# A change to a kernel

A Trainium2 kernel in raw Bass. Each change is traced through the code before it is run; then its result is given, and at the end why.

## The inputs

From the reference program:

~~~python
D_MODEL = 1024
BATCH = 1
SEQ = 512
DEPTH = 2
PLE_DIM = 256
D_FF = 2816
HEAD_DIM = 64
QBLK = 128
NUM_BUCKETS = 32
MAX_DISTANCE = 128
NEG = -1e30
FORCE = 1e6
EPS = 1e-6
NSA_HEADS = 6
NSA_KV_HEADS = 2
NSA_GROUP = NSA_HEADS // NSA_KV_HEADS
CMP_BLOCK = 32
CMP_STRIDE = 16
CMP_HIDDEN = 256
SLC_BLOCK = 64
N_SELECT = 16
WINDOW = 512
DIFF_HEADS = 4
DIFF_QK_DIM = HEAD_DIM // 2
HGRN_HEADS = 6
HGRN_KEY_DIM = 64
HGRN_VAL_DIM = 64
HGRN_CHUNK = 64
NSA_WIDTH = NSA_HEADS * HEAD_DIM
KV_WIDTH = NSA_KV_HEADS * HEAD_DIM
DIFF_WIDTH = DIFF_HEADS * HEAD_DIM
HGRN_WIDTH = HGRN_HEADS * HGRN_VAL_DIM
HGRN_KEY_WIDTH = HGRN_HEADS * HGRN_KEY_DIM
MIX_WIDTH = NSA_WIDTH + DIFF_WIDTH + HGRN_WIDTH
N_BIAS_HEADS = NSA_HEADS + DIFF_HEADS
IN_SIZES = (NSA_WIDTH, KV_WIDTH, KV_WIDTH, KV_WIDTH, KV_WIDTH, KV_WIDTH, KV_WIDTH, NSA_HEADS * 3,
            DIFF_WIDTH, DIFF_WIDTH, DIFF_WIDTH,
            HGRN_KEY_WIDTH, HGRN_KEY_WIDTH, HGRN_WIDTH, HGRN_WIDTH)
~~~

The reference program's inputs, by name, type and shape:

~~~text
x: float32 [1, 512, 1024]
p: float32 [2, 1, 512, 256]
rel_bias: float32 [32, 10]
hgrn_lb_logits: float32 [2, 384]
ffn1_norm: float32 [2, 1024]
ffn1_w_gate: float32 [2, 1024, 2816]
ffn1_w_up: float32 [2, 1024, 2816]
ffn1_w_down: float32 [2, 2816, 1024]
mix_norm: float32 [2, 1024]
w_in: float32 [2, 1024, 3474]
w_out: float32 [2, 1024, 1024]
nsa_q_norm: float32 [2, 64]
nsa_k_norm: float32 [2, 3, 64]
nsa_cmp_pos: float32 [2, 2, 32, 64]
nsa_cmp_w1: float32 [2, 2, 2048, 256]
nsa_cmp_w2: float32 [2, 2, 256, 64]
diff_q_norm: float32 [2, 32]
diff_k_norm: float32 [2, 32]
diff_lambda: float32 [2, 4, 32]
diff_subln: float32 [2, 64]
hgrn_out_norm: float32 [2, 64]
ffn2_norm: float32 [2, 1024]
ffn2_w_gate: float32 [2, 1024, 2816]
ffn2_w_up: float32 [2, 1024, 2816]
ffn2_w_down: float32 [2, 2816, 1024]
ple_norm: float32 [2, 1024]
ple_w_gate: float32 [2, 1024, 1024]
ple_w_proj: float32 [2, 256, 1024]
ple_post_norm: float32 [2, 1024]
~~~

## The kernel

This version passes the check below. Parts that the changes do not touch are left out, as marked.

~~~python
import math
from contextlib import ExitStack
import numpy as np
import concourse.bass as bass
from concourse import mybir
from concourse.alu_op_type import AluOpType as ALU
ACT = mybir.ActivationFunctionType
AX = mybir.AxisListType
F32 = mybir.dt.float32
F32R = mybir.dt.float32r
U32 = mybir.dt.uint32
P = 128
D_MODEL, SEQ, DEPTH, PLE_DIM, D_FF = 1024, 512, 2, 256, 2816
HEAD = 64
# ... lines 15 to 18 left out
CMP_BLOCK, CMP_STRIDE, CMP_HIDDEN = 32, 16, 256
NCMP = SEQ // CMP_STRIDE - 1
CPAD = 32
PAIRS = CMP_BLOCK // 2
DIFF_HEADS, DIFF_QK = 4, 32
HGRN_HEADS = 6
KT = D_MODEL // P
FT = D_FF // P
QT = SEQ // P
THIRDS = ((0, 8), (8, 15), (15, 22))
BIAS_HEADS = NSA_HEADS + DIFF_HEADS
LINE = P + SEQ
WIDE = KT * P
SLOTS = 3
AHEAD = 2
LEVELS = 9
# ... lines 35 to 53 left out
for _name, _n in (("gq", 1), ("gdq", 1), ("gsub", 1), ("nlam", 1), ("lam2", 64), ("e", 8),
                  ("max", 3), ("tot", 3), ("rec", 3), ("lb", 6), ("lc", 6), ("li", 6), ("ab", 6), ("rt", 4),
                  ("nm", 16), ("sum", 16), ("coef", 16), ("t01", 3), ("cmax", 24), ("csum", 24), ("ccoef", 24)):
    SMALL[_name] = (_at, _n)
    _at += _n
NSMALL = _at
TILES = ["ck", "cv", "hf0", "hf1", "hf2", "hq0", "hq1", "hq2", "sk", "wk", "nq0", "nq1", "nq2", "dk0", "dk1", "dq0",
# ... lines 61 to 74 stand in the diff
CMP_PART_AT = {0: 2, 1: 3, 2: 3, 3: 4, 4: 5, 5: 6, 6: 7, 7: 8}
def chunk_order():
    order = []
# ... lines 78 to 86 stand in the diff
            order += [(name + "_gate", ft), (name + "_up", ft)]
        for dt in range(KT):
            order += [(name + "_down", dt, third) for third in range(3)]
    order += [("ple_proj", h) for h in range(2)]
    order += [("ple_gate", dt) for dt in range(KT)]
    return order
CHUNKS = chunk_order()
CHUNK = {key: n for n, key in enumerate(CHUNKS)}
# ... lines 95 to 110 left out
class Counts:
    def __init__(self, nc, ctx, known):
        self.nc, self.ctx, self.known, self.layer = nc, ctx, known, 0
        self.sems, self.n, self.seen, self.bank, self.frees, self.slot = {}, {}, {}, {}, {}, {}
# ... lines 115 to 120 left out
    def tick(self, kind, *key, frees=None, layer=None):
        key = (self.layer if layer is None else layer, *key)
        self.n[kind] = self.n.get(kind, 0) + 1
        assert (kind, *key) not in self.seen, (kind, *key)
        self.seen[(kind, *key)] = self.n[kind]
        if frees is not None:
            content = (self.layer, frees)
            assert content not in self.frees, content
            self.frees[content] = (kind, *key)
        return self.sem(kind), 1
    def done(self, kind, *key, layer=None):
        if not self.known:
            return self.sem(kind), 1
        return self.sem(kind), self.known["seen"][(kind, self.layer if layer is None else layer, *key)]
# ... lines 135 to 139 left out
    def facts(self):
        return {"kinds": sorted(k for k in self.sems if k != "any"), "seen": self.seen, "frees": self.frees,
                "bank": self.bank, "slot": self.slot}
def layers(nc, a, known):
    nc.disable_value_cache = True
    ctx = ExitStack()
    with ctx:
        def sem(name):
            return ctx.enter_context(nc.semaphore(name))
        place = {"at": 16512}
        def sb(name, shape, dt=F32):
            size = int(np.prod(shape[1:])) * 4
            t = nc.alloc_sbuf_tensor_at(name, shape, dt, offset=place["at"])
# ... lines 153 to 156 left out
        xh, xl = sb("xh", [P, KT, SEQ], F32R), sb("xl", [P, KT, SEQ], F32R)
        raw = sb("raw", [P, SLOTS, WIDE])
        wh, wl = sb("wh", [P, SLOTS, WIDE], F32R), sb("wl", [P, SLOTS, WIDE], F32R)
        const = sb("const", [P, NCONST])
        lmask = sb("lmask", [P, 7, P])
        cols, ends = sb("cols", [P, NCOLS]), sb("ends", [P, DEPTH, len(ENDS) * KT])
        small = sb("small", [P, NSMALL])
# ... lines 164 to 172 stand in the diff
        rb2 = sb("rb2", [P, SEQ])
        pg = sb("pg", [P, 2, SEQ])
        place["at"] = region
        mixed = sb("mixed", [P, KT, SEQ])
        gates = sb("gates", [P, QT, 18])
# ... lines 178 to 183 left out
        vv = sb("vv", [P, QT, 4, P])
# ... lines 185 to 208 left out
        hv = sb("hv", [P, QT, 3, P])
# ... lines 210 to 234 left out
        def sm(name, k=0, n=1):
            at = SMALL[name][0] + k
            return small[:, at:at + n]
# ... lines 238 to 251 left out
        tick, done, freed = counts.tick, counts.done, counts.freed
        def bank_of(content):
            if not known:
                return main[0]
            which, n = known["bank"][(counts.layer, content)]
            return (main, side)[which][n % 4]
# ... lines 258 to 272 left out
        with nc.Block() as block:
# ... lines 274 to 337 left out
            def _(pe):
                turn, held = {0: 0, 1: 0, 2: 0}, {}
                def take(content, which=1, at=None):
                    if which == 2:
                        which, at = SHARED[turn[2] % len(SHARED)]
                        turn[2] += 1
                    elif at is None:
                        at = turn[which] % 4
                        turn[which] += 1
                    if (which, at) in held:
                        layer, old = held[which, at]
                        pe.wait_ge(*freed(old, layer=layer))
                    held[which, at] = (counts.layer, content)
                    counts.bank[(counts.layer, content)] = (which, at)
                    return (main, side)[which][at]
                def three(out, lh, ll, rh, rl, start, stop, **kw):
                    nc.tensor.matmul(out, lh, rh, start=start, stop=False, **kw)
                    nc.tensor.matmul(out, lh, rl, start=False, stop=False, **kw)
                    return nc.tensor.matmul(out, ll, rh, start=False, stop=stop, **kw)
                def chunk(key):
                    c, n = counts.layer * NCHUNKS + CHUNK[key], chunk_width(key)
                    pe.wait_ge(*done("weights_lo", c, layer="all"))
                    return wh[:, c % SLOTS, 0:n], wl[:, c % SLOTS, 0:n]
# ... lines 361 to 376 left out
                def head_squares(name, blocks, n=SEQ, which=1):
                    out = take(("head_squares", name), which)
                    pe.wait_ge(*done("head_sq", name))
                    nc.tensor.matmul(out[:, 0:n], const_(blocks), zs[:, slot_of(name) % 2, 0:n], start=True,
                                     stop=True).then_inc(*tick("head_squares", name))
# ... lines 382 to 435 left out
                def level(p, lev):
# ... lines 437 to 443 left out
                    if lev < 7:
                        parts = [(t * P, t * P, t * P, P) for t in range(QT)]
                    elif lev == 7:
                        parts = [(t * P, 2 * t * P, (2 * t + 1) * P, P) for t in range(2)]
                    else:
                        parts = [(2 * t * P, t * P, 2 * P, 2 * P) for t in range(2)]
                    for n, (o, s, t, w) in enumerate(parts):
                        for hh in range(2):
# ... lines 452 to 454 left out
                            mm = nc.tensor.matmul(outs[hh][:, o:o + w], first[:, s:s + P], second[:, t:t + w],
                                                  start=True, stop=True)
                            if n == len(parts) - 1:
                                mm.then_inc(*(tick("hgrn_scores", g, hh) if lev >= 0 else tick("hgrn_same", p, hh)))
                def hgrn_values(p):
# ... lines 460 to 462 left out
                    for j in range(QT):
                        for hh in range(2):
                            rows = slice(HEAD * hh, HEAD * hh + HEAD)
                            mm = nc.tensor.matmul(out[rows, j * P:(j + 1) * P], hv[:, j, p, rows],
                                                  sdiag[:, hh, j * P:(j + 1) * P], start=(j == 0),
                                                  stop=False, skip_group_check=True)
                        for hh in range(2):
                            if j < QT - 1:
                                rows = slice(HEAD * hh, HEAD * hh + HEAD)
                                o = (0, 3, 5)[j] * P
                                mm = nc.tensor.matmul(out[rows, (j + 1) * P:SEQ], hv[:, j, p, rows],
# ... lines 474 to 492 stand in the diff
                    kv = k // 4
                    if k % 4 == 0:
                        hidden[kv] = take(("hidden", kv))
                        pe.wait_ge(*done("windows", kv))
                    pe.wait_ge(w1_in[k % W1_SLOTS], 16 * (counts.layer * W1_LOADS[k % W1_SLOTS] + k // W1_SLOTS + 1))
                    for m in range(4 * (k % 4), 4 * (k % 4) + 4):
                        mm = nc.tensor.matmul(hidden[kv][0:n2, 0:CMP_HIDDEN], w2c[:, m, :],
                                              w1[:, k % W1_SLOTS, m % 4, :],
                                              start=(m == 0), stop=(m == PAIRS - 1))
                    mm.then_inc(*tick("cmp_part", k))
                def cmp_turn(kv):
                    out = take(("hiddenT", kv))
                    pe.wait_ge(*done("cmp_gelu", kv))
                    for k in range(2):
                        mm = nc.tensor.transpose(out[:, k * n2:(k + 1) * n2], hid[0:n2, k * P:(k + 1) * P],
                                                 const_("ident")[0:n2, 0:n2])
                    mm.then_inc(*tick("cmp_turned", kv))
                def cmp_make(kv):
# ... lines 511 to 513 left out
                    for g in range(2):
                        for k in range(2):
                            pad = w2p[:, kv, k, 1 - g:3 - g, :].rearrange("p a d -> p (a d)")
                            part = hidT[:, k, g * NCMP:(g + 1) * NCMP]
                            if kv == 0:
                                mm = nc.tensor.matmul(out[:, CPAD * g:CPAD * g + NCMP], pad, part,
                                                      start=(k == 0), stop=(k == 1))
                            else:
                                mm = nc.tensor.matmul(out[CPAD * g:CPAD * g + NCMP, 0:P], part, pad,
# ... lines 523 to 540 left out
                def compressed_scores():
                    pe.wait_ge(*done("kc"))
                    pe.wait_ge(*done("normed", "nq2", 0))
                    for part, rs in enumerate(((0, 1), (2,))):
                        out = take(("cmp_scores", part))
                        for n, (r, i) in enumerate((r, i) for r in rs for i in range(QT)):
                            mm = nc.tensor.matmul(out[:, n * 2 * CPAD:(n + 1) * 2 * CPAD],
                                                  q[:, r, i * P:(i + 1) * P], kc[:], start=True, stop=True)
                        mm.then_inc(*tick("cmp_scores", part))
                def turn_compressed():
                    pe.wait_ge(*done("cmp_probs"))
                    for r in range(3):
                        out = take(("cmp_turn", r))
                        for i in range(QT):
                            mm = nc.tensor.transpose(out[0:2 * CPAD, i * P:(i + 1) * P], cp[:, r * QT + i, :],
                                                     const_("ident"))
                        mm.then_inc(*tick("cmp_probsT", r))
# ... lines 558 to 576 left out
                def transposes(u):
                    for part, js in enumerate(((0,), (1,), (2, 3))):
                        for g in range(2 if u < NSA_HEADS else 1):
# ... lines 580 to 582 left out
                            for j in js:
                                for i in range(j, QT):
                                    at = row0(i) + j * P
                                    mm = nc.tensor.transpose(out[:, to:to + P], probs[u % 2][g][:, at:at + P],
# ... lines 587 to 590 left out
                def values(u):
                    if u < NSA_HEADS:
# ... lines 593 to 599 left out
                        for j in range(QT):
                            for g in range(NSA_KV):
                                rows = slice(HEAD * g, HEAD * g + HEAD)
                                pe.wait_ge(*freed(("t", u, g, min(j, 2))))
                                mm = nc.tensor.matmul(outs[r][rows, j * P:SEQ], vv[:, j, b, rows],
                                                      probsT[g][:, col0(j):col0(j + 1)], start=False,
                                                      stop=False, skip_group_check=True)
                    else:
                        d = u - NSA_HEADS
                        t = d // 2
                        if d % 2 == 0:
                            outs[3 + t] = take(("diff", t), 0, 2 * ((3 + t) % 2))
                        rows = slice(HEAD * (d % 2), HEAD * (d % 2) + HEAD)
                        for j in range(QT):
                            pe.wait_ge(*freed(("t", u, 0, min(j, 2))))
                            mm = nc.tensor.matmul(outs[3 + t][rows, j * P:SEQ], vv[:, j, 2 + t, rows],
                                                  dpT[:, col0(j):col0(j + 1)], start=(j == 0), stop=False,
# ... lines 617 to 623 stand in the diff
                        if dt == 0:
                            pe.wait_ge(*done("x_lo", "mixed", k))
                        w = slice(n * P, (n + 1) * P)
                        mm = three(out[:], h[:, w], l[:, w], xh[:, k, :], xl[:, k, :], n == 0, n == len(EARLY) - 1)
                    mm.then_inc(*tick("product", ("wout_early", dt)))
                def attention():
# ... lines 630 to 635 stand in the diff
                        if u + 1 < MAPS:
                            scores(u + 1, 0)
                            scores(u + 1, 1)
                        if u:
                            values(u - 1)
                        if u + 1 < MAPS:
                            scores(u + 1, 2)
                        if u in TILE_AT:
                            from_x((TILE_AT[u],), at=1)
                        for dt in OUT_AT.get(u, ()):
                            out_early(dt)
                        if TILE_AT.get(u - 1) in NORMED:
                            head_squares(TILE_AT[u - 1], "sum32", which=2)
# ... lines 649 to 657 stand in the diff
                        key = ("wout_late", dt // 4)
                        if dt % 4 == 0:
                            h, l = chunk(key)
                        for n, k in enumerate(LATE):
# ... lines 662 to 665 left out
                            mm = three(out[:], h[:, w], l[:, w], xh[:, k, :], xl[:, k, :], n == 0, n == 1)
                        mm.then_inc(*(tick("product", key) if dt % 4 == 3 else tick("product", key, dt % 4)))
# ... lines 668 to 697 left out
            def _(act):
                at = {"hi": 0, "logs": False}
                def log_tables():
                    if not at["logs"]:
                        nc.scalar.preload_act_table_set("natural_log_exp_and_others")
                        at["logs"] = True
                def split(upto):
                    upto = min(counts.layer * NCHUNKS + upto, len(EVERY) - 1)
                    while at["hi"] <= upto:
                        c = at["hi"]
                        n = chunk_width(EVERY[c][1])
                        act.wait_ge(raw_full[c % SLOTS], 16 * (c // SLOTS + 1))
                        if c >= SLOTS:
                            before, key = EVERY[c - SLOTS]
                            act.wait_ge(*done("product", key, layer=before))
                        nc.scalar.activation(wh[:, c % SLOTS, 0:n], raw[:, c % SLOTS, 0:n],
                                             ACT.Copy).then_inc(*tick("weights_hi", c, layer="all"))
                        at["hi"] += 1
# ... lines 716 to 735 left out
                def head_square(name, operand, n=SEQ):
                    k = len(norm_order)
                    if k >= 2:
                        act.wait_ge(*done("head_squares", norm_order[k - 2]))
                    norm_order.append(name)
                    counts.slot[(counts.layer, name)] = k
                    nc.scalar.activation(zs[:, k % 2, 0:n], operand, ACT.Square).then_inc(*tick("head_sq", name))
                def head_factor(name, width, n=SEQ):
                    log_tables()
                    key = ("head_squares", name)
                    k = norm_order.index(name)
                    out = rn[k % 2][:, 0:n]
                    act.wait_ge(*done(*key))
                    if k >= 2:
                        act.wait_ge(*done(*NORM_READER[norm_order[k - 2]]))
                    nc.scalar.activation(out, bank_of(key)[:, 0:n], ACT.Ln, bias=const_("eps"),
                                         scale=1.0 / width).then_inc(*tick("head_ln", name, frees=key))
                    act.wait_ge(*done("head_ln", name))
                    nc.scalar.activation(out, out, ACT.Exp, scale=-0.5).then_inc(*tick("head_factor", name))
                def ffn(name, nxt, gain):
                    for ft in range(FT + 1):
# ... lines 757 to 774 left out
                        if name == "ffn1" and ft == 1:
                            act.wait_ge(*done("exponents"))
                            nc.scalar.activation(sm("e", 0, 8), sm("e", 0, 8),
                                                 ACT.Exp).then_inc(*tick("exponentials"))
# ... lines 779 to 787 left out
                def project(group, step):
                    names = GROUP_OF[group]
                    if step < len(names):
# ... lines 791 to 794 left out
                        if name in NORMED:
                            act.wait_ge(*done("scaled", name))
                            head_square(name, z[:, Z_SLOT[name], :])
                    else:
                        split(CHUNK[("nat" + group, step - len(names))] + AHEAD)
# ... lines 800 to 827 stand in the diff
                        act.wait_ge(*done("log_forget", p - 1))
                    f = hf[:, p, :]
                    act.wait_ge(*done("scaled", f"hf{p}"))
                    nc.scalar.activation(ta[:], f, ACT.Abs).then_inc(*tick("forget", p, 0))
                    act.wait_ge(*done("forget", p, 0))
                    nc.scalar.activation(ta[:], ta[:], ACT.Exp, scale=-1.0).then_inc(*tick("forget", p, 1))
# ... lines 834 to 839 left out
                    nc.scalar.activation(tb[:], tb[:], ACT.Exp, scale=-1.0).then_inc(*tick("forget", p, 4))
# ... lines 841 to 844 left out
                    nc.scalar.activation(f, f, ACT.Exp).then_inc(*tick("forget", p, 6))
                def decay(g):
                    p, lev = g // LEVELS, g % LEVELS
                    e = ev[:, g % 2, :]
                    if lev < 7:
                        act.wait_ge(*done("exponent", g, 1))
                        nc.scalar.activation(e, e, ACT.Exp).then_inc(*tick("decay", p, lev))
# ... lines 852 to 859 left out
                    for t in range(QT):
                        ts = slice(t * P, (t + 1) * P)
                        if t in before:
                            ins = nc.scalar.activation(e[:, ts], c[:, ts], ACT.Exp, bias=before[t],
                                                       scale=-1.0)
# ... lines 865 to 867 left out
                def far_scores(p, lev):
                    parts = ((0, 0, 1), (5, 1, 2)) if lev == 7 else ((1, 0, 2), (3, 2, 4))
                    for hh in range(2):
                        key = ("h", p, lev, hh)
                        act.wait_ge(*done("hgrn_scores", p * LEVELS + lev, hh))
                        if p:
                            act.wait_ge(*done("hgrn_values", p - 1))
                        else:
                            act.wait_ge(*done("log_forget", 2))
                        for n, (to, lo, hi) in enumerate(parts):
                            nc.scalar.activation(
                                soff[:, hh, to * P:(to + hi - lo) * P], bank_of(key)[:, lo * P:hi * P],
                                ACT.Copy).then_inc(*tick("far_scores", p, lev, hh, n,
                                                         frees=key if n else None))
# ... lines 882 to 908 stand in the diff
                    hgrn_square(2)
                def load_w1(k):
                    act.dma_start(w1[:, k % W1_SLOTS], a["cmp_w1"][counts.layer, k // 4, k % 4]).then_inc(
                        w1_in[k % W1_SLOTS], 16)
                def load_compression():
                    act.wait_ge(*done("product", ("ffn1_down", KT - 1, 2)))
# ... lines 915 to 918 left out
                def shift_pairs(kv):
                    act.wait_ge(*done("scaled", ("ck", "cv")[kv]))
# ... lines 921 to 964 left out
                def turned(u, parts):
                    for g, part in parts:
# ... lines 967 to 971 left out
                        nc.scalar.activation(to[:, col0(a):col0(b)],
                                             bank_of(("t", u, g, part))[:, 0:col0(b) - col0(a)],
                                             ACT.Copy).then_inc(*tick("probsT_a", u, g, part,
                                                                      frees=("t", u, g, part)))
                def attention():
                    act.dma_start(biasB[:], bias_lines(NSA_HEADS, DIFF_HEADS)).then_inc(bias_in[1], 16)
                    for u in range(MAPS + 1):
                        if u >= 3 and u % 2 == 1 and u < NSA_HEADS + 2:
                            r = (u - 3) // 2
                            act.wait_ge(*done("values_used", 2 * r + 1))
                            nc.scalar.activation(mixed[:, r, :], bank_of(("nsa", r))[:],
                                                 ACT.Copy).then_inc(*tick("mixed", r, frees=("nsa", r)))
# ... lines 984 to 996 left out
                        if TILE_AT.get(u - 2) in NORMED:
                            head_factor(TILE_AT[u - 2], DIFF_QK)
                        if u in TILE_AT:
                            split(CHUNK[(TILE_AT[u],)] + AHEAD)
                        if u:
                            turned(u - 1, ACT_TURNS[u - 1 < NSA_HEADS])
# ... lines 1003 to 1029 stand in the diff
                        if dt % 4 == 0:
                            split(CHUNK[("wout_late", dt // 4)] + AHEAD)
                        act.wait_ge(*done("x_new", "out", dt))
                        if dt in EARLY:
                            split_x("ffn2", "ffn2", dt)
                        square("ffn2", dt, x[:, dt, :])
                        if dt == EARLY[-2]:
                            act.wait_ge(*done("product", ("wout_late", 1)))
                            for k in LATE:
                                split_x("ffn2", "ffn2", k)
                def mixed_hi(k):
                    act.wait_ge(*done(*MIXED[k]))
                    nc.scalar.activation(xh[:, k, :], mixed[:, k, :], ACT.Copy).then_inc(*tick("x_hi", "mixed", k))
# ... lines 1043 to 1046 left out
                for layer in range(DEPTH):
# ... lines 1048 to 1051 left out
                    if layer:
                        act.wait_ge(*done("product", ("ple_gate", KT - 1), layer=layer - 1))
# ... lines 1054 to 1092 left out
            def _(dve):
                at = {"lo": 0}
                def split(upto):
                    upto = min(counts.layer * NCHUNKS + upto, len(EVERY) - 1)
                    while at["lo"] <= upto:
                        c = at["lo"]
                        n = chunk_width(EVERY[c][1])
                        dve.wait_ge(*done("weights_hi", c, layer="all"))
                        nc.vector.tensor_tensor(wl[:, c % SLOTS, 0:n], raw[:, c % SLOTS, 0:n],
                                                wh[:, c % SLOTS, 0:n], ALU.subtract).then_inc(
                                                    *tick("weights_lo", c, layer="all"))
                        at["lo"] += 1
# ... lines 1105 to 1210 left out
                def scaled(name, out):
                    dve.wait_ge(*done("product", (name,)))
                    nc.vector.tensor_tensor(out, bank_of((name,))[:], rb[:],
                                            ALU.mult).then_inc(*tick("scaled", name, frees=(name,)))
# ... lines 1215 to 1248 left out
                            nc.vector.tensor_copy(sm("rt", 0, 4), bank_of("turned")[:, 0:SEQ:P]).then_inc(
                                *tick("factor_turned", frees="turned"))
# ... lines 1251 to 1295 left out
                def keep(p, lev):
                    V = nc.vector
                    for hh in range(2):
# ... lines 1299 to 1301 left out
                        if lev < 0:
                            dve.wait_ge(*done("hgrn_same", p, hh))
                            if p:
                                dve.wait_ge(*done("hgrn_values", p - 1))
                            eye = const_("ident")[:, None, :].broadcast_to([P, QT, P])
                            ins = V.tensor_tensor(out, src, eye, ALU.mult)
                        else:
                            dve.wait_ge(*done("hgrn_scores", p * LEVELS + lev, hh))
# ... lines 1310 to 1313 left out
                        ins.then_inc(*tick("near_scores", p, lev, hh, frees=key))
                def branch_gates():
                    V = nc.vector
                    dve.wait_ge(*done("gate_exp"))
# ... lines 1318 to 1321 left out
                def hgrn():
                    for p in range(3):
                        for lev in range(-1, LEVELS):
                            g = p * LEVELS + lev
                            if lev >= 0:
# ... lines 1327 to 1338 stand in the diff
                                compressed_probs()
                def out_norm(key, tile, gain, kind, n):
                    dve.wait_ge(*done("head_factor", key))
                    nc.vector.scalar_tensor_tensor(out=mixed[:, tile, :], in0=bank_of(key)[:], scalar=gain,
# ... lines 1343 to 1356 left out
                def cmp_hidden(kv):
# ... lines 1358 to 1360 left out
                    nc.vector.tensor_copy(hidT[:].rearrange("p k n -> p (k n)"),
                                          bank_of(("hiddenT", kv))[:, 0:2 * n2]).then_inc(
# ... lines 1363 to 1406 left out
                def compressed_scores():
                    V = nc.vector
                    mask = const_("cmask")
                    for part, (r0, nr) in enumerate(((0, 2), (2, 1))):
                        dve.wait_ge(*done("cmp_scores", part))
                        w = QT * 2 * CPAD
                        V.tensor_tensor(cp[:, r0 * QT:(r0 + nr) * QT, :].rearrange("p (r i) n -> p r (i n)", r=nr),
                                        bank_of(("cmp_scores", part))[:, 0:nr * w].rearrange(
                                            "p (r n) -> p r n", r=nr),
                                        mask[:, None, :].broadcast_to([P, nr, w]), ALU.add).then_inc(
                                            *tick("cmp_masked", part, frees=("cmp_scores", part)))
                    flat = cp[:].rearrange("p a (g n) -> p (a g) n", g=2)
                    dve.wait_ge(*done("cmp_masked", 1))
                    link(V.tensor_reduce(sm("cmax", 0, 24), flat, AX.X, ALU.max))
                    V.tensor_tensor(flat, flat, sm("cmax", 0, 24)[:, :, None].broadcast_to([P, 24, CPAD]),
                                    ALU.subtract).then_inc(*tick("cmp_minus_max"))
# ... lines 1423 to 1491 left out
                def attention():
                    V = nc.vector
                    for u in range(MAPS + 1):
# ... lines 1495 to 1499 left out
                        if u == 0:
                            out_norm(("hgrn", 2), 7, col("hout"), "hgrn_out", 2)
                        if u - 1 in TILE_AT:
                            scaled(TILE_AT[u - 1], z[:, Z_SLOT[TILE_AT[u - 1]], :])
                        if u in TILE_AT:
# ... lines 1505 to 1531 stand in the diff
                    dve.wait_ge(*done("product", ("wout_early", dt)))
                    nc.vector.tensor_tensor(x[:, dt, :], bank_of(("wout_early", dt))[:], x[:, dt, :],
                                            ALU.add).then_inc(*tick("x_part", dt, frees=("wout_early", dt)))
                def products_out():
                    for dt in range(KT):
# ... lines 1537 to 1539 left out
                        dve.wait_ge(*(done("product", key) if d == 3 else done("product", key, d)))
                        dve.wait_ge(*done("x_part", dt))
                        nc.vector.tensor_tensor(x[:, dt, :], bank_of(("wout", dt))[:], x[:, dt, :],
                                                ALU.add).then_inc(*tick("x_new", "out", dt, frees=("wout", dt)))
# ... lines 1544 to 1551 left out
                def mixed_lo(k):
                    dve.wait_ge(*done("x_hi", "mixed", k))
                    nc.vector.tensor_tensor(xl[:, k, :], mixed[:, k, :], xh[:, k, :],
                                            ALU.subtract).then_inc(*tick("x_lo", "mixed", k))
# ... lines 1556 to 1620 left out
        at, n = CONST[name]
# ... lines 1622 to 1636 left out
    distance = SEQ - 1 - np.arange(LINE)
# ... lines 1638 to 1641 left out
    for lev in range(7):
# ... lines 1643 to 1662 left out
    parts = {**cut, "nq": nq}
# ... lines 1664 to 1669 left out
    for group, list_ in (("C", ("hi", "ng")), ("A", ("sv", "wv", "dv"))):
# ... lines 1671 to 1714 left out
~~~

## The check

Each version is built for the chip and then run in the instruction-level simulator with its race detector on. The run must end, and the outputs must be finite and agree with the reference within bounds. A version can fail by a data race, a semaphore race, a deadlock, NaN or inf, wrong values, a read of memory that it has not written, or a refusal by the build. The simulator fills memory that was never written with NaN and refuses most reads of bytes that still belong to an earlier tile.

## Change 1, to the kernel above

~~~diff
--- before.py
+++ after.py
@@ -61,14 +61,31 @@
          "dq1", "hg0", "hg1", "hg2"]
 NORMED = ["sk", "wk", "nq0", "nq1", "nq2", "dk0", "dk1", "dq0", "dq1"]
 Z_SLOT = {name: n % 3 for n, name in enumerate(TILES[8:])}
-GROUP_OF = {"C": TILES[0:8], "A": TILES[8:13], "B": TILES[13:20]}
+GROUP_OF = {"C": TILES[0:8], "A": ["nq0", "nq1", "nq2", "sk", "wk", "dk0", "dk1"],
+            "B": ["dq0", "dq1", "hg0", "hg1", "hg2"]}
 NAT = {"C": 402, "A": 512}
-STEPS = {"C": 12, "A": 9}
-BESIDE_HGRN = {(0, 1): 0, (0, 4): 1, (0, 8): 2, (1, 1): 3, (1, 5): 4, (2, 0): 5, (2, 2): 6, (2, 5): 7, (2, 8): 8}
+STEPS = {"C": 12}
+NAT_SLOTS = 8
+FIRST_SLOT, LAST_SLOT = 9, 26
+def slot_parts():
+    names, n = GROUP_OF["A"][:-1], LAST_SLOT - FIRST_SLOT + 1
+    units = [(name, k) for name in names for k in range(KT)]
+    parts, last = {}, {}
+    for s in range(n):
+        for name, k in units[len(units) * s // n:len(units) * (s + 1) // n]:
+            parts.setdefault(FIRST_SLOT + s, {}).setdefault(name, []).append(k)
+            last[name] = FIRST_SLOT + s
+    for s, ks in ((27, [0, 1]), (28, [2, 3]), (29, [4, 5])):
+        parts[s] = {GROUP_OF["A"][-1]: ks}
+    return parts, last
+PARTS, LAST_PART = slot_parts()
+def tiles_after(slot, distance):
+    return [name for name in GROUP_OF["A"][:-1] if LAST_PART[name] + distance == slot]
 MAPS = NSA_HEADS + DIFF_HEADS
-TILE_AT = {u: name for u, name in enumerate(TILES[13:20])}
-OUT_AT = {9: (0, 1), 10: (2, 3)}
+TILE_AT = {-1: GROUP_OF["A"][-1], **{u: name for u, name in enumerate(GROUP_OF["B"])}}
+OUT_AT = {8: (0, 1), 9: (2, 3), 10: (4, 5)}
 EARLY, LATE = (0, 1, 2, 5, 6, 7), (3, 4)
+MIXED_AT = {6: (0, 1), 7: (2, 5, 6, 7)}
 SHARED = ((1, 0), (1, 1), (1, 2), (1, 3), (0, 3))
 W1_SLOTS = 3
 W1_LOADS = [len(range(b, 8, W1_SLOTS)) for b in range(W1_SLOTS)]
@@ -78,9 +95,9 @@
     for name in ("ffn1", "mix", "ffn2"):
         if name == "mix":
             for group in "CAB":
-                order += [(tile,) for tile in GROUP_OF[group]]
-                if group in NAT:
-                    order += [("nat" + group, c) for c in range(4)]
+                nat = [("nat" + group, c) for c in range(4)] if group in NAT else []
+                own = [(tile,) for tile in GROUP_OF[group]]
+                order += nat + own if group == "A" else own + nat
             order += [("wout_early", dt) for dt in range(KT)] + [("wout_late", h) for h in range(2)]
             continue
         for ft in range(FT):
@@ -164,9 +181,10 @@
         rb, acc = sb("rb", [P, SEQ]), sb("acc", [P, SEQ])
         sq = sb("sq", [P, 2, SEQ])
         region = place["at"]
+        place["at"] = region + (P - region) % 2048
         ffh, ffl = sb("ffh", [P, FT, SEQ], F32R), sb("ffl", [P, FT, SEQ], F32R)
         fg, fu = sb("fg", [P, 2, SEQ]), sb("fu", [P, 2, SEQ])
-        place["at"] = region
+        place["at"] = region + (P - region) % 2048
         emb = sb("emb", [P, 2, SEQ])
         embh, embl = sb("embh", [P, 2, SEQ], F32R), sb("embl", [P, 2, SEQ], F32R)
         emby = sb("emby", [P, KT, SEQ])
@@ -474,19 +492,48 @@
                                                       soff[:, hh, o:o + (QT - 1 - j) * P], start=False,
                                                       stop=False, skip_group_check=True)
                     mm.then_inc(*tick("hgrn_values", p))
+                def natural_half(c, half):
+                    w = NAT["A"]
+                    if c == 0 and half == 0:
+                        nat_outs["A"] = [take(("natA", t, "out"), 0) for t in range(QT)]
+                    h, l = chunk(("natA", c)) if half == 0 else nat_outs["chunk"]
+                    nat_outs["chunk"] = h, l
+                    k, ks = 2 * c + half, slice(half * w, (half + 1) * w)
+                    for t in range(QT):
+                        ts = slice(t * P, (t + 1) * P)
+                        mm = three(nat_outs["A"][t][:, 0:w], xh[:, k, ts], xl[:, k, ts], h[:, ks], l[:, ks],
+                                   k == 0, k == KT - 1)
+                    if half:
+                        mm.then_inc(*tick("product", ("natA", c)))
+                opened = {}
+                def tile_part(name, ks):
+                    if ks[0] == 0:
+                        opened[name] = (take((name,), 0, 1 if name == TILE_AT[-1] else None), *chunk((name,)))
+                    out, h, l = opened[name]
+                    for k in ks:
+                        w = slice(k * P, (k + 1) * P)
+                        mm = three(out[:], h[:, w], l[:, w], xh[:, k, :], xl[:, k, :], k == 0, k == KT - 1)
+                    if ks[-1] == KT - 1:
+                        mm.then_inc(*tick("product", (name,)))
                 def hgrn():
-                    for p in range(3):
-                        for lev in range(-1, LEVELS):
-                            level(p, lev)
-                            if p and lev == 0:
-                                head_squares(("hgrn", p - 1), "sum64")
-                            if (p, lev) in BESIDE_HGRN:
-                                project("A", BESIDE_HGRN[p, lev])
-                            if (p, lev) == (2, 2):
-                                compressed_scores()
-                            if (p, lev) == (2, 7):
-                                turn_compressed()
-                        hgrn_values(p)
+                    for slot in range(3 * (LEVELS + 1)):
+                        p, lev = slot // (LEVELS + 1), slot % (LEVELS + 1) - 1
+                        level(p, lev)
+                        if p and lev < 0:
+                            hgrn_values(p - 1)
+                        if p and lev == 0:
+                            head_squares(("hgrn", p - 1), "sum64")
+                        if slot < NAT_SLOTS:
+                            natural_half(slot // 2, slot % 2)
+                        for name, ks in PARTS.get(slot, {}).items():
+                            tile_part(name, ks)
+                        for name in tiles_after(slot, 2):
+                            head_squares(name, "sum32" if name[0] == "d" else "sum64")
+                        if (p, lev) == (2, 2):
+                            compressed_scores()
+                        if (p, lev) == (2, 7):
+                            turn_compressed()
+                    hgrn_values(2)
                 n2 = 2 * NCMP
                 hidden = {}
                 def cmp_part(k):
@@ -617,7 +664,7 @@
                                                   skip_group_check=True)
                     mm.then_inc(*tick("values_used", u))
                 def out_early(dt):
-                    which, at = (0, 1) if dt in (0, 2) else (2, None)
+                    which, at = (2, None) if dt % 2 else (0, 1)
                     out = take(("wout_early", dt), which, at)
                     h, l = chunk(("wout_early", dt))
                     for n, k in enumerate(EARLY):
@@ -630,6 +677,7 @@
                     for part in range(3):
                         scores(0, part)
                     head_squares(("hgrn", 2), "sum64", which=2)
+                    tile_part(TILE_AT[-1], [6, 7])
                     for u in range(MAPS + 1):
                         if u:
                             transposes(u - 1)
@@ -649,9 +697,8 @@
                         if u == MAPS - 1:
                             head_squares(("diff", 0), "sum64", which=2)
                 def products_out():
-                    out_early(4)
                     head_squares(("diff", 1), "sum64", which=2)
-                    for dt in range(5, KT):
+                    for dt in range(6, KT):
                         out_early(dt)
                     for dt in range(KT):
                         out = take(("wout", dt), 0)
@@ -800,28 +847,22 @@
                     if 0 < step <= len(names) and names[step - 1] in NORMED:
                         name = names[step - 1]
                         head_factor(name, DIFF_QK if name[0] == "d" else HEAD)
-                    if group in NAT and step == len(names) + 3:
+                    if step == len(names) + 3:
                         act.wait_ge(*done("product", ("nat" + group, 3)))
                         act.wait_ge(*done("factor_turned"))
                         for t in range(QT):
                             key = ("nat" + group, t, "out")
                             o = bank_of(key)
-                            if group == "C":
-                                nc.scalar.activation(hv[:, t, :, :], o[:, 0:3 * P].rearrange(
-                                    "p (a d) -> p a d", a=3), ACT.Copy, scale=sm("rt", t)).then_inc(
-                                        *tick("values", "C", t, 0))
-                                nc.scalar.activation(gates[:, t, :], o[:, 384:402], ACT.Copy,
-                                                     scale=sm("rt", t)).then_inc(
-                                                         *tick("values", "C", t, 3, frees=key))
-                            else:
-                                nc.scalar.activation(vv[:, t, :, :], o[:].rearrange("p (a d) -> p a d", a=4),
-                                                     ACT.Copy, scale=sm("rt", t)).then_inc(
-                                                         *tick("values", "A", t, frees=key))
-                        if group == "C":
-                            log_tables()
-                            act.wait_ge(*done("values", "C", QT - 1, 3))
-                            nc.scalar.activation(gates[:], gates[:], ACT.Exp,
-                                                 scale=-1.0).then_inc(*tick("gate_exp"))
+                            nc.scalar.activation(hv[:, t, :, :], o[:, 0:3 * P].rearrange(
+                                "p (a d) -> p a d", a=3), ACT.Copy, scale=sm("rt", t)).then_inc(
+                                    *tick("values", "C", t, 0))
+                            nc.scalar.activation(gates[:, t, :], o[:, 384:402], ACT.Copy,
+                                                 scale=sm("rt", t)).then_inc(
+                                                     *tick("values", "C", t, 3, frees=key))
+                        log_tables()
+                        act.wait_ge(*done("values", "C", QT - 1, 3))
+                        nc.scalar.activation(gates[:], gates[:], ACT.Exp,
+                                             scale=-1.0).then_inc(*tick("gate_exp"))
                 def forget_gate(p):
                     log_tables()
                     if p:
@@ -882,27 +923,45 @@
                 def hgrn_square(p):
                     act.wait_ge(*done("hgrn_values", p))
                     head_square(("hgrn", p), bank_of(("hgrn", p))[:])
+                def natural_values(ts):
+                    act.wait_ge(*done("product", ("natA", 3)))
+                    for t in ts:
+                        key = ("natA", t, "out")
+                        nc.scalar.activation(vv[:, t, :, :], bank_of(key)[:].rearrange("p (a d) -> p a d", a=4),
+                                             ACT.Copy, scale=sm("rt", t)).then_inc(
+                                                 *tick("values", "A", t, frees=key))
                 def hgrn():
                     log_tables()
                     for p in range(3):
                         for lev in range(-1, LEVELS):
                             g = p * LEVELS + lev
+                            slot = g + p + 1
                             if lev >= 0 and g + 2 < 3 * LEVELS:
                                 decay(g + 2)
                             if p and lev == -1:
                                 hgrn_square(p - 1)
-                            if p and lev == 0:
+                            if p and lev == 1:
                                 head_factor(("hgrn", p - 1), HEAD)
+                            for name in tiles_after(slot, 3):
+                                head_factor(name, DIFF_QK if name[0] == "d" else HEAD)
                             if lev >= 7:
                                 far_scores(p, lev)
+                            if slot < NAT_SLOTS and slot % 2 == 0:
+                                split(CHUNK[("natA", slot // 2)] + AHEAD)
+                            if slot in (NAT_SLOTS, NAT_SLOTS + 1):
+                                natural_values(((0, 1), (2, 3))[slot - NAT_SLOTS])
+                            for name, ks in PARTS.get(slot, {}).items():
+                                if ks[0] == 0:
+                                    split(CHUNK[(name,)] + AHEAD)
+                            for name in tiles_after(slot, 1):
+                                act.wait_ge(*done("scaled", name))
+                                head_square(name, z[:, Z_SLOT[name], :])
                             if (p, lev) == (2, 1):
                                 act.wait_ge(*done("decayed", 2 * LEVELS - 1, 1))
                                 act.wait_ge(line_out, 16)
                                 act.dma_start(biasA[:], bias_lines(0, NSA_HEADS)).then_inc(bias_in[0], 16)
                             if (p, lev) == (2, 7):
                                 keep_compressed()
-                            if (p, lev) in BESIDE_HGRN:
-                                project("A", BESIDE_HGRN[p, lev])
                             if (p, lev) == (2, 4):
                                 act.wait_ge(*done("cmp_minus_max"))
                                 nc.scalar.activation(cp[:], cp[:], ACT.Exp).then_inc(*tick("cmp_exp"))
@@ -1003,27 +1062,27 @@
                         if TILE_AT.get(u - 1) in NORMED:
                             act.wait_ge(*done("scaled", TILE_AT[u - 1]))
                             head_square(TILE_AT[u - 1], z[:, Z_SLOT[TILE_AT[u - 1]], :])
-                        if u == 8:
+                        if u == 6:
                             act.wait_ge(*done("scaled", "hg2"))
                             nc.scalar.activation(z[:], z[:], ACT.Silu).then_inc(*tick("out_gate"))
                             at["logs"] = False
                             log_tables()
                             act.wait_ge(*done("product", ("hg2",)))
-                            for k in EARLY[:3]:
-                                mixed_hi(k)
-                            for k in EARLY[3:]:
-                                mixed_hi(k)
-                        for dt in OUT_AT.get(u, ()):
-                            split(CHUNK[("wout_early", dt)] + AHEAD)
+                        for k in MIXED_AT.get(u, ()):
+                            mixed_hi(k)
+                        if u - 1 in OUT_AT:
+                            split(CHUNK[("wout_early", OUT_AT[u - 1][1])] + AHEAD)
+                        if u in OUT_AT:
+                            split(CHUNK[("wout_early", OUT_AT[u][0])] + AHEAD)
                         if u == MAPS:
                             head_factor(("diff", 0), HEAD)
                             mixed_hi(LATE[0])
                     act.wait_ge(*done("values_used", MAPS - 1))
                     head_square(("diff", 1), bank_of(("diff", 1))[:])
-                    split(CHUNK[("wout_early", 4)] + AHEAD)
+                    split(CHUNK[("wout_early", 5)] + AHEAD)
                     head_factor(("diff", 1), HEAD)
                     mixed_hi(LATE[1])
-                    for dt in range(5, KT):
+                    for dt in range(6, KT):
                         split(CHUNK[("wout_early", dt)] + AHEAD)
                 def products_out():
                     for dt in range(KT):
@@ -1327,12 +1386,20 @@
                                 exponents(g + 2)
                             if lev < 7:
                                 keep(p, lev)
-                            if p and lev == 0:
+                            if p and lev == 1:
                                 out_norm(("hgrn", p - 1), 4 + p, col("hout"), "hgrn_out", p - 1)
                             if (p, lev) == (0, 0):
                                 branch_gates()
-                            if (p, lev) in BESIDE_HGRN:
-                                project("A", BESIDE_HGRN[p, lev])
+                            slot = g + p + 1
+                            for name in tiles_after(slot, 1):
+                                scaled(name, z[:, Z_SLOT[name], :])
+                            if slot < NAT_SLOTS and slot % 2 == 0:
+                                split(CHUNK[("natA", slot // 2)] + AHEAD)
+                            for name, ks in PARTS.get(slot, {}).items():
+                                if ks[0] == 0:
+                                    split(CHUNK[(name,)] + AHEAD)
+                            for name in tiles_after(slot, 3):
+                                normed(name)
                             if (p, lev) == (2, 3):
                                 compressed_scores()
                             if (p, lev) == (2, 5):
@@ -1505,27 +1572,28 @@
                             split(CHUNK[(TILE_AT[u],)] + AHEAD)
                         if TILE_AT.get(u - 2) in NORMED:
                             normed(TILE_AT[u - 2])
-                        if u == 8:
+                        if u == 6:
                             dve.wait_ge(*done("out_gate"))
                             for p in range(3):
                                 V.tensor_tensor(mixed[:, 5 + p, :], mixed[:, 5 + p, :],
                                                 z[:, Z_SLOT[f"hg{p}"], :], ALU.mult).then_inc(*tick("gated", p))
-                            for k in EARLY:
-                                mixed_lo(k)
+                        for k in MIXED_AT.get(u, ()):
+                            mixed_lo(k)
                         for dt in OUT_AT.get(u - 1, ()):
                             add_early(dt)
-                        for dt in OUT_AT.get(u, ()):
-                            split(CHUNK[("wout_early", dt)] + AHEAD)
+                        if u - 1 in OUT_AT:
+                            split(CHUNK[("wout_early", OUT_AT[u - 1][1])] + AHEAD)
+                        if u in OUT_AT:
+                            split(CHUNK[("wout_early", OUT_AT[u][0])] + AHEAD)
                         if u == MAPS:
                             out_norm(("diff", 0), LATE[0], sm("gsub"), "diff_out", 0)
                     for dt in OUT_AT[MAPS]:
                         add_early(dt)
-                    split(CHUNK[("wout_early", 4)] + AHEAD)
+                    split(CHUNK[("wout_early", 5)] + AHEAD)
                     mixed_lo(LATE[0])
                     out_norm(("diff", 1), LATE[1], sm("gsub"), "diff_out", 1)
                     mixed_lo(LATE[1])
-                    add_early(4)
-                    for dt in range(5, KT):
+                    for dt in range(6, KT):
                         split(CHUNK[("wout_early", dt)] + AHEAD)
                         add_early(dt)
                 def add_early(dt):
~~~

### Trace

1. Hunks in diff order.
 - Constants: group A becomes nq0, nq1, nq2, sk, wk, dk0, dk1 and B becomes dq0, dq1, hg0–hg2. `PARTS`, `LAST_PART` and `tiles_after` are new. `TILE_AT` gains key -1 (dk1), `OUT_AT` changes, and `MIXED_AT` is new.
 - `chunk_order`: natA now comes before A's tiles.
 - Allocation: the ffn and embedding regions start at an address that is 128 modulo 2048.
 - PE `hgrn`: a 30-slot loop with `natural_half` and `tile_part`; `hgrn_values(p-1)` moves behind `level(p,-1)`.
 - PE `out_early`, `attention`, `products_out`: banks and dt order.
 - ACT: `project` keeps only C; `natural_values` is new; `hgrn`, `attention` and the splits move.
 - DVE: the same moves for `scaled`, `normed`, `split`, `mixed_lo`, `add_early`.

2. Slot arithmetic. `units` has 6*8 = 48 entries and n = 18. Boundaries 48*s//18 are 0, 2, 5, 8, 10, 13, 16, and so on, so a tile takes exactly three slots of 2, 3 and 3 units. nq0 runs in 9–11, nq1 12–14, nq2 15–17, sk 18–20, wk 21–23, dk0 24–26. dk1 has k 0–5 in 27–29 and [6,7] in attention. `LAST_PART` is 11, 14, 17, 20, 23, 26. Every accumulation gets k == 0 once and k == 7 once.

3. Weight ring: do consumers follow CHUNKS with three slots? PE uses natA0–3 in slots 0–7, then the seven tiles, B, then wout. At slot 2k `split(natA k + 2)` waits on the product of natA(k-1), done in PE slot 2k-1. At slot 9 the split to nq2 waits on natA3 (slot 7); at 12, sk waits on nq0 (slot 11). At 27, dq1 waits on dk0 (slot 26). At u=0, hg0 waits on dk1, which PE finishes before its loop. Each wait looks back; the ring closes.

4. wout splits. u=8: early2 waits on hg2. u=9: early3 waits on early0 and early4 on early1, both issued by PE at u=8. u=10: early5 and early6 wait on early2 and early3, from u=9. Afterwards early7 waits on early4, then late0 on 5 and late1 on 6. DVE mirrors this. No cycle.

5. z slots. `Z_SLOT` still follows TILES, so the new order uses 2,0,1,0,1,2,0,1,2,0,1,2. Does sk (slot 0) overwrite nq1 (slot 0) early? `normed("nq1")` is at slot 17 and `scaled("sk")` at slot 21, and before the latter DVE waits in `keep` for PE's scores, which stand behind DVE's own slot-18 exponents. `normed` follows `head_factor`, which follows the PE's `head_squares` and so ACT's `head_square` read. wk against nq2 is slot 24 against 20. dk1 is scaled at u=0, after sk's normed at 23; hg0 at u=3, after dk1's normed at u=1. Closed.

6. Norm chain order. ACT squares: hgrn0@10, nq0@12, nq1@15, nq2@18, hgrn1@20, sk@21, wk@24, dk0@27. PE sums one slot later, ACT factors at 12, 14, 17, 20, 22, 23, 26, 29. The two-deep `zs` waits on `head_squares` k-2 and `rn` on the reader k-2; for wk@26 that reader is hgrn1's `out_norm` at DVE slot 22. At slot 12 ACT factors hgrn0 before waiting for `scaled("nq0")`, and DVE needs that factor before scaling nq0. Consistent.

7. Moved `hgrn_values`. `keep(p,-1)` waits for `hgrn_values(p-1)` before overwriting `sdiag`; far scores wait similarly for `soff`. PE issues `level(p,-1)` first and then the values, so DVE's wait meets a PE instruction already reachable. `hgrn_square(p-1)` waits on it as well. No cycle.

8. Side banks, taking `level` as two takes of the default side rotation (its take lines are left out). Tightest point, with slot 27 ending on A+3: slot 28 has level A, A+1, dk0 sums A+2, compressed turns A+3, A, A+1. The second and third turns need `far_scores(2,7)`, which ACT issues before `keep_compressed`. Slot 29's level needs A+2, freed by `head_factor("dk0")`; that now stands ahead of `far_scores(2,8)` on ACT, so it closes. At slot 23 compressed scores need sk's sums bank, freed by ACT in slot 23 before its far-score section. Fine.

9. Main banks. natA takes four at slot 0; `natural_values` frees them at slots 8 and 9. nq0 at 9 needs the first, freed at 8. If `hgrn_values` also rotates over main (its take is left out), the order from base b is nq0 b, hgrn0 b+1, nq1 b+2, nq2 b+3, sk b, hgrn1 b+1, wk b+2, dk0 b+3, hgrn2 b. Every earlier holder is freed by a prior slot.

10. dk1 is pinned to main 1 and stays open from slot 27 until attention. Could `hgrn_values(2)` ask for main 1? Then PE would wait for `scaled("dk1")`, whose product stands later on PE: a self-deadlock. This needs b = 1 in some layer. A's rotating tile takes rise from five to six, so the layer-1 base shifts by one against before. The counts of ffn takes and the hgrn bank choice are left out, so b cannot be formed. This remains an open risk, not a finding.

11. natA values. `rt` is read without a new `factor_turned` wait; ACT already waited on it in group C's last step, earlier on its own stream. A copy of a 512-column PSUM bank into `vv` by ScalarE with a per-partition scale is legal. Whether `vv` shares bytes with compression buffers is left out.

12. Entry to attention. PE issues scores(0), the hgrn2 sums and dk1's [6,7]. DVE at u=0 already waited through `out_norm(("hgrn",2))` on work behind scores(0), so `scaled("dk1")` right after adds no earlier dependency. ACT's `head_square("dk1")` waits on that; PE sums at the end of u=0; factor and normed are at u=1. dq1 is normed at u=3, before diff maps begin at u=6.

13. Gates. hg2 is produced at u=4 and scaled at u=5; Silu over all of z at u=6 waits on it, after dq1's normed. `mixed_hi(0)` and `(1)` follow `mixed` 0 and 1, copied at u=3 and 5; `mixed` 2 is copied at u=7 before `mixed_hi(2)`. The overwrite of `xh` waits on the hg2 product, the last mix reader; `mixed_lo` waits on `x_hi`. Tiles 5–7 wait on DVE's gating at u=6.

14. `out_early` banks. Even dt share main 1: dt=2 waits on `add_early(0)`, reached by DVE at u=9; dt=4 on `add_early(2)` at u=10; dt=6 on `add_early(4)` after the loop. Odd dt use the five-bank shared rotation. If transposes use it too, early1 in X is followed by three transposes, early3 in X+4, then diff0 sums in X, freed by DVE's u=9 adds. No wait points forward. Each dt is added once: 0–3 inside the loop, 4–5 after it, 6–7 last.

15. Region shift. Growth is under 2048 bytes and the total cannot be formed. Both moved regions hold whole-tile buffers under their old names, and `ffh` still meets the mix tiles behind the product waits.

16. Weighing. No printed line gives a certain failure. The riskiest access is dk1's open accumulation in main 1 across `hgrn_values(2)`; its unseen bank choice decides it, with deadlock the likely form if it collides. Memory aliasing of the earlier `vv` write ranks second. The printed handshakes close, so the forecast is a pass with moderate confidence.

Verdict before the run: it passes the check (chance of passing: 62 in 100).

### Result

The version passed the check. It also gave the right result on a Trainium2 chip.

## Why change 1 passed

A near version deadlocked:

~~~text
DeadlockException: Deadlock detected!
simulate(): machine quiescent with 15 timeline(s) still parked — deadlock:
  Core 0: DVE waits for ACT, ACT waits for PE, PE waits for DVE.
  Core 0: DVE is stuck at I-17171 (TensorTensor, kernel.py:1157): weights_hi (Sem215) is 99 and must be >= 100. ACT I-13698 (Activation, kernel.py:760) would add 1, but ACT is stuck at it; 268 more instructions would add to it.
  Core 0: ACT is stuck at I-13698 (Activation, kernel.py:760): product (Sem201) is 96 and must be >= 97. PE I-4612 (Matmult, kernel.py:374) would add 1, but comes 20 instructions after I-4585, where PE is stuck; 295 more instructions would add to it.
[cut]
~~~

From that version to this one:

~~~diff
--- before.py
+++ after.py
@@ -1071,6 +1071,8 @@
                         for k in MIXED_AT.get(u, ()):
                             mixed_hi(k)
-                        for dt in OUT_AT.get(u, ()):
-                            split(CHUNK[("wout_early", dt)] + AHEAD)
+                        if u - 1 in OUT_AT:
+                            split(CHUNK[("wout_early", OUT_AT[u - 1][1])] + AHEAD)
+                        if u in OUT_AT:
+                            split(CHUNK[("wout_early", OUT_AT[u][0])] + AHEAD)
                         if u == MAPS:
                             head_factor(("diff", 0), HEAD)
@@ -1078,4 +1080,5 @@
                     act.wait_ge(*done("values_used", MAPS - 1))
                     head_square(("diff", 1), bank_of(("diff", 1))[:])
+                    split(CHUNK[("wout_early", 5)] + AHEAD)
                     head_factor(("diff", 1), HEAD)
                     mixed_hi(LATE[1])
@@ -1579,10 +1582,13 @@
                         for dt in OUT_AT.get(u - 1, ()):
                             add_early(dt)
-                        for dt in OUT_AT.get(u, ()):
-                            split(CHUNK[("wout_early", dt)] + AHEAD)
+                        if u - 1 in OUT_AT:
+                            split(CHUNK[("wout_early", OUT_AT[u - 1][1])] + AHEAD)
+                        if u in OUT_AT:
+                            split(CHUNK[("wout_early", OUT_AT[u][0])] + AHEAD)
                         if u == MAPS:
                             out_norm(("diff", 0), LATE[0], sm("gsub"), "diff_out", 0)
                     for dt in OUT_AT[MAPS]:
                         add_early(dt)
+                    split(CHUNK[("wout_early", 5)] + AHEAD)
                     mixed_lo(LATE[0])
                     out_norm(("diff", 1), LATE[1], sm("gsub"), "diff_out", 1)
~~~

The place most easily broken is the weight ring at wout. `split` fills chunk c only after `act.wait_ge(*done("product", key, layer=before))` for chunk c - SLOTS, and SLOTS is 3. Each call loads AHEAD = 2 chunks on, so the call for early1 loads early3, which needs early0's product. PE issues that product at u = 8, after `scores(u + 1, 2)`.

The near version made both calls of OUT_AT[8] at u = 8. Its message fits: layer 0 has 68 ffn1 chunks, 12 of C, 11 of A and 5 of B, so early0 is chunk 96, the 97th product. DVE wants `weights_hi` 100, chunk 99, which is early3. ACT wants `product` 97. PE is stuck 20 instructions before that matmul, on DVE. PE's own wait is not named; likely it is for a bank that DVE frees after its u = 8 splits.

The passing version calls only early0's split at u = 8, loading early2, which needs hg2's product from u = 4. `if u - 1 in OUT_AT:` moves early1's call to u = 9 on ACT and DVE, so both engines can get past u = 8 without early0. Early4, 5, 6 and 7 likewise wait on products 1, 2, 3 and 4 from an earlier trip. The rule comes from the code, and the message confirms it.

The trace in hindsight. The forecast was right. Step 4 decided it: it names early3 on early0 and early4 on early1, with PE issuing both at u=8 and the splits standing at u=9. It did not say that the same split at u=8 would close a cycle. Steps 8, 9, 10 and 14 rested on left-out take lines. The pass settles step 10's doubt: no `hgrn_values(2)` bank collision with dk1 stopped the run. On step 11's doubt it shows only that no sharing of bytes by `vv` stopped this run.

To carry over. When prefetch calls for a slot ring are moved between loop trips, compute for each call which older chunk's product it waits for, and check that the engine producing it can reach that product without anything the waiting engines do later.
